# A change to a kernel

A Trainium2 kernel in raw Bass. Each change is traced through the code before it is run; then its result is given, and at the end why.

## The inputs

From the reference program:

~~~python
D_MODEL = 1024
BATCH = 1
SEQ = 256
DEPTH = 2
EPS = 1e-6
NEG_INF = -1e30
HEAD_DIM = 64
ATT_HEADS = 8
ATT_WIDTH = ATT_HEADS * HEAD_DIM
MOBA_BLOCK = 256
MOBA_TOPK = 3
MOBA_Q_CHUNK = 32
ROPE_THETA = 10000.0
CONV_WIDTH = 256
CONV_GROUPS = 4
CONV_KERNEL = 31
GLA_HEADS = 4
GLA_DK = 64
GLA_DV = 64
GLA_KWIDTH = GLA_HEADS * GLA_DK
GLA_VWIDTH = GLA_HEADS * GLA_DV
GLA_GATE_RANK = 16
GLA_TAU = 16.0
GLA_CHUNK = 64
MIX_WIDTH = ATT_WIDTH + CONV_WIDTH + GLA_VWIDTH
IN_WIDTH = 3 * ATT_WIDTH + 2 * CONV_WIDTH + 2 * GLA_KWIDTH + 2 * GLA_VWIDTH + GLA_GATE_RANK
D_FF = 2816
FFN_RES = 0.5
N_MOD = 9
DEPTH_2 = 4
N_MIXERS = 3
MEM_LEN = 256
DA_HEADS = 8
DA_QK_DIM = 64
DA_V_DIM = 2 * DA_QK_DIM
Q_BLOCK = 128
REL_BUCKETS = 32
REL_MAX_DIST = 128
HG_EXPAND = 128
HG_HEADS = D_MODEL // HG_EXPAND
HG_V_DIM = D_MODEL // HG_HEADS
HG_CHUNK = 64
SG_CHUNK = 128
SG_GROUPS = 8
SG_WIDTH = D_MODEL
SG_GROUP_DIM = SG_WIDTH // SG_GROUPS
CA_HEADS = 4
CA_HEAD_DIM = D_MODEL // CA_HEADS
def setup_inputs(seed=0):
    out = dict(first_inputs(seed))
    for name, value in second_inputs(seed + 1).items():
        if name != "x":
            out[name + "_2"] = value
    return out
def setup_inputs(seed=0):
    import zlib
    import numpy as np
    out = dict(_drawn_inputs(seed))
    spreads = {}
    factors = {'ffn1_norm': 2.807,
     'q_norm': 8.0,
     'k_norm': 8.0,
     'conv_b': 2.83,
     'conv_norm_g': 2.887,
     'conv_norm_b': 5.801,
     'gla_gate_b': 5.476,
     'gla_out_norm': 5.093,
     'ffn2_norm': 3.195,
     'norm_cross_2': 8.0,
     'norm_mem_2': 8.0,
     'norm_final_2': 2.819,
     'da_lk1_2': 3.573,
     'da_lk2_2': 6.297,
     'da_subln_2': 3.188,
     'hg_lower_bounds_2': 5.121,
     'hg_onorm_2': 6.033,
     'sg_vnorm_2': 8.0}
    for name, (base, spread) in spreads.items():
        noise = np.random.default_rng([zlib.crc32(name.encode()), seed]).standard_normal(out[name].shape)
        drawn = base * np.exp(spread * noise) if base else spread * noise
        out[name] = __import__('jax').numpy.asarray(drawn.astype(out[name].dtype))
    for name, factor in factors.items():
        out[name] = (out[name] * factor).astype(out[name].dtype)
    return out
~~~

## The kernel

This version passes the check below. Parts that the changes do not touch are left out, as marked.

~~~python
from contextlib import ExitStack
import numpy as np
import concourse.bass as bass
from concourse import mybir
F32 = mybir.dt.float32
F32R = mybir.dt.float32r
I32 = mybir.dt.int32
ALU = mybir.AluOpType
ACT = mybir.ActivationFunctionType
AX = mybir.AxisListType
P = 128
D = 1024
KT = D // P
S = 256
# ... lines 15 to 17 left out
DFF = 2816
STEPS = DFF // 256
# ... lines 20 to 22 left out
SLOTS = 4
UNIT = 2048
AHEAD = SLOTS - 1
# ... lines 26 to 43 left out
        at, n = CONST[name]
# ... lines 45 to 83 left out
    at = 0
# ... lines 85 to 95 left out
class Stage:
    def __init__(self, kind, i=None, gain=None, ready=None, bank=None, mod=None, source=None, free=None,
                 pos=None, reads=None, modnorm=None, units=None, src=None, name=None, l=None, mixer=None,
                 uses=None, ada=None, last=None, gn=None, heads=None, masked=None, pairs=None, tree=None,
                 rope=None, j=None, layer=None, n=None, h=None, early=False, late=None, add=None, defer=None, turn=None, then=None):
        self.kind = kind
        self.i, self.gain, self.ready, self.bank = i, gain, ready, bank
        self.mod, self.source, self.free, self.pos = mod, source, free, pos
        self.reads, self.modnorm, self.units, self.src = reads, modnorm, units, src
        self.name, self.l, self.mixer, self.uses = name, l, mixer, uses
        self.ada, self.last, self.gn, self.heads = ada, last, gn, heads
        self.masked, self.pairs, self.tree, self.rope = masked, pairs, tree, rope
        self.j, self.layer, self.n, self.h, self.early, self.late = j, layer, n, h, early, late
        self.add, self.defer, self.turn, self.then = add, defer, turn, then
class Unit:
    def __init__(self, pos, slot, use, read, what, cols=256, token_major=False, bank=True):
        self.pos, self.slot, self.use, self.read, self.bank = pos, slot, use, read, bank
        self.what, self.cols, self.token_major = what, cols, token_major
class Plan:
    def __init__(self):
        self.stream = []
        self.slot = 0
        self.uses = [0] * SLOTS
        self.reads = [0] * SLOTS
        self.stages = []
    def unit(self, src, size, what, cols=256, token_major=False, bank=True):
# ... lines 122 to 126 left out
        self.slot = (s + 1) % SLOTS
        return u
    def columns(self, w, c0, n, what, token_major=False, cols=256, bank=True):
        view = w.rearrange("(k p) m -> p k m", p=P)
        return [self.unit(view[:, :, c0 + 256 * i:c0 + 256 * i + cols], KT * cols, (what, i), cols, token_major, bank)
                for i in range(n)]
# ... lines 133 to 135 left out
        st = Stage(kind="ffn", uses=list(self.uses), reads=list(self.reads), pos=len(self.stream))
        st.slots = [(s + i) % SLOTS for i in range(SLOTS)]
# ... lines 138 to 145 left out
        self.slot = s
# ... lines 147 to 151 left out
def build(nc, a, out):
    ctx = ExitStack()
    with ctx:
        def sb(name, shape, dt=F32):
            return ctx.enter_context(nc.sbuf_tensor(name, shape, dt))
# ... lines 157 to 161 left out
        x = sb("x", [P, KT, S])
        hhi = sb("hhi", [P, KT, S], F32R)
        hlo = sb("hlo", [P, KT, S], F32R)
        mhi = sb("mhi", [P, KT, S], F32R)
# ... lines 166 to 173 stand in the diff
        silu_c = sb("silu_c", [P, KT])
        taps = sb("taps", [P, DEPTH1, 2, CONV_K])
        rstd = sb("rstd", [P, 2, S])
        cs = sb("cs", [P, 2, S])
# ... lines 178 to 181 left out
        W = sb("work", [P, 12800])
        ps = ctx.enter_context(nc.psum_tensor("ps", [P, 8, 512], F32))
        scratch = nc.dram_tensor("bias_rows", (P, 8, 384), F32, kind="Internal").ap()
        def const(name, rows=P):
            at, n = CONST[name]
            return con[0:rows, at:at + n]
        ident, ones, block = const("ident"), const("ones"), const("block")
# ... lines 189 to 195 stand in the diff
            if len(dims) == 2:
                return v.rearrange("p (a b) -> p a b", a=dims[0])
            if len(dims) == 3:
                return v.rearrange("p (a b c) -> p a b c", a=dims[0], b=dims[1])
            return v
        norm_x = work(0, KT, S)
        silu_a, product = work(2048, 2, S), work(2560, 2, S)
# ... lines 203 to 227 left out
        d_sq, d_rs = work(10496, 512), work(11008, 512)
        hq, hk, hf, hv = work(0, KT, S), work(2048, KT, S), work(4096, KT, S), work(6144, ST, D)
        h_A = work(8192, 8, 3 * P)
        h_sq, h_rs, h_gate = work(4096, 512), work(4608, 512), work(2048, KT, S)
# ... lines 232 to 238 stand in the diff
        hi_done = [sem(f"unit_hi{i}") for i in range(SLOTS)]
        lo_done = [sem(f"unit_lo{i}") for i in range(SLOTS)]
        used = [sem(f"unit_used{i}") for i in range(SLOTS)]
        read = [sem(f"bank_read{i}") for i in range(SLOTS)]
# ... lines 243 to 264 left out
        plan = Plan()
        stages = plan.stages
        tally = dict.fromkeys("add defer norm modnorm ffn gn heads masked pairs tree rope project out diff".split(), 0)
        def take(name, n=1):
            tally[name] += n
            return tally[name] - n
        last_use = [None]
        def norm(name, i, ready, bank, mod=None, source=None):
            st = Stage(kind="norm", i=take("norm"), gain=(name, KT * i), ready=ready, bank=bank, mod=mod,
                       source=source, free=last_use[0], pos=len(plan.stream), reads=list(plan.reads),
                       modnorm=take("modnorm", mod is not None))
            stages.append(st)
            return st
        def project(name, units, src="h", l=0):
            if src == "h":
                last_use[0] = units[-1]
            stages.append(Stage(kind="project", units=units, src=src, name=name, l=l, free=()))
            return units
# ... lines 283 to 294 left out
        stages.append(Stage(kind="prologue"))
        norm("norm_mem_2", 0, [(q["tok_copied"], p + 1) for p in range(4)], 4, source="mem")
        stages.append(Stage(kind="start"))
        ready = [(q["tok_copied"], p + 5) for p in range(4)]
        for l in range(DEPTH1):
            norm("ffn1_norm", l, ready, 2, mod=(l, 0))
            ready = ffn(a["ffn1_w_in"][l], a["ffn1_w_out"][l], mod=(l, 0), ada=((8, (4, 4) + 8 * (2,)), (52, 10 * (2,)))[l])
# ... lines 302 to 310 left out
            stages.append(Stage(kind="mix1", l=l, units=units, last=units[-1], gn=take("gn", 5), heads=take("heads", 8),
                                masked=take("masked", 8), pairs=take("pairs", 4), tree=take("tree"),
                                rope=take("rope", 4)))
            ready = out_project(a["mix_w_out"][l], mod=(l, 1))
# ... lines 315 to 327 stand in the diff
                units = project("diff", plan.columns(w, 0, 4, "dq") + plan.columns(w, D, 4, "dk")
                                + plan.columns(w, 2 * D, 4, "dv", token_major=True))
                stages.append(Stage(kind="diff", j=j, layer=i, units=units, last=units[-1], n=take("diff"),
                                    heads=take("heads", 8), masked=take("masked", 8), pairs=take("pairs", 4),
# ... lines 332 to 343 left out
            else:
                w = a["sg_w_in_2"][j]
                units = project("sgu", plan.columns(w, 0, 4, "su") + plan.columns(w, D, 4, "sv", token_major=True))
# ... lines 347 to 365 stand in the diff
        for st in stages:
# ... lines 367 to 373 stand in the diff
            for u in units:
                if u.bank:
                    need[u.slot] = u.read + 1
            return [(read[s], n) for s, n in need.items()]
# ... lines 378 to 381 left out
        def split_ahead(split):
            at = [0]
            last = {}
            def ahead(pos, far=AHEAD):
                while at[0] < n_stream and at[0] <= pos + far:
                    s, use, _, size = plan.stream[at[0]]
                    if last.get(s, -1) >= max(pos, 0):
                        return
                    split(s, use, size)
                    last[s] = at[0]
                    at[0] += 1
# ... lines 393 to 414 left out
        def rows2(v):
            return v.rearrange("p (a b) -> p a b", a=2)
# ... lines 417 to 421 left out
        def _(sp):
# ... lines 423 to 425 left out
            def stream(upto):
# ... lines 427 to 453 left out
            for st in stages:
# ... lines 455 to 487 left out
                elif st.kind == "ffn":
                    stream(st.pos + 2)
                    if st.ada:
                        u, per = st.ada
                        stream(st.pos + 2 + 4)
                        if st.i:
                            sp.wait_ge(q["norm_lo"], 8 * (st.h + 1))
# ... lines 495 to 500 left out
                elif st.kind in ("project", "mix1", "out"):
                    if st.kind == "project" and st.name == "diff":
                        d = next(t for t in stages if t.kind == "diff" and t.units is st.units)
                        sp.wait_ge(q["ffn_lo"], STEPS * (3 + d.layer) + 1)
# ... lines 505 to 508 left out
                    if st.kind == "project" and st.name == "sgu":
                        sp.wait_ge(q["ffn_lo"], STEPS * 5 + 1)
# ... lines 511 to 520 left out
        def _(pool):
            nc.gpsimd.memset(gate_w[96:128, :, :], 0.0).then_inc(q["pro_s"], 1)
            for s, use, _, size in plan.stream:
# ... lines 524 to 526 left out
                if use > 0:
                    pool.wait_ge(used[s], use)
                nc.gpsimd.tensor_tensor(wlo[:, s, 0:size], raw[:, s, 0:size], whi[:, s, 0:size].bitcast(F32),
                                        ALU.subtract).then_inc(lo_done[s], 1)
        @block_.scalar
        def _(act):
            f = nc.scalar.activation
            def round_hi(s, use, size):
                act.wait_ge(landed[s], 16 * (use + 1))
                if use > 0:
                    act.wait_ge(used[s], use)
                f(whi[:, s, 0:size], raw[:, s, 0:size], ACT.Copy).then_inc(hi_done[s], 1)
            ahead = split_ahead(round_hi)
            def prologue(st):
                for p in range(4):
                    act.wait_ge(q["tok_turned"], p + 1)
                    f(x[:, 2 * p:2 * p + 2, :], ps[:, 4 + p, :], ACT.Copy).then_inc(q["tok_copied"], 1)
                act.wait_ge(*PRO.at(0, "vec"))
                f(silu_c[:, :], col("c", 0, KT), ACT.Silu).then_inc(q["c_ready"], 1)
# ... lines 546 to 553 left out
            def start(st):
                for p in range(4):
                    act.wait_ge(q["tok_turned"], 4 + p + 1)
                    act.wait_ge(q["norm_t"], 8)
                    act.wait_ge(q["norm_sq"], 4)
                    f(x[:, 2 * p:2 * p + 2, :], ps[:, 4 + p, :], ACT.Copy).then_inc(q["tok_copied"], 1)
# ... lines 560 to 562 left out
            def norm(st):
                i = st.i
                log_exp_tables()
                if 8 * i > 0:
# ... lines 567 to 586 stand in the diff
                        l, n = st.mod
                        at = 72 * l + 8 * (3 * n) + k
                        f(hi[:, k, :], norm_x[:, k, :], ACT.Identity, bias=mods[:, at:at + 1]).then_inc(q["norm_hi"], 1)
                if i:
                    ahead(st.pos)
            def ffn(st):
                A, B, _, O1 = st.slots
# ... lines 594 to 607 stand in the diff
                ahead(ffn_pos(st, STEPS)[3] - 2, 2)
            COPIES = {
                "c_r": (ACT.Silu, 1.0, lambda i: c_r), "c_g": (ACT.Copy, 1.0, lambda i: c_g),
                "c_k": (ACT.Copy, 1.0, lambda i: c_k), "c_q": (ACT.Copy, 0.125, lambda i: c_q),
                "conv_g": (ACT.Sigmoid, 1.0, lambda i: conv_sig),
                "dq": (ACT.Copy, 0.125, lambda i: dq[:, 2 * i:2 * i + 2, :]),
                "dk": (ACT.Copy, 1.0, lambda i: dk[:, 2 * i:2 * i + 2, :]),
                "hq": (ACT.Silu, 1.0, lambda i: hq[:, 2 * i:2 * i + 2, :]),
# ... lines 616 to 622 stand in the diff
            def take_out(u):
                ahead(u.pos)
                name, i = u.what
# ... lines 626 to 628 left out
                if name == "hf":
                    f(hf[:, 2 * i:2 * i + 2, :], ps[:, u.slot, :], ACT.Sigmoid)
                    f(hk[:, 2 * i:2 * i + 2, :], ps[:, u.slot, :], ACT.Sigmoid, scale=-1.0).then_inc(read[u.slot], 1)
                    return
                func, scale, dst = COPIES[name]
                src = ps[:, u.slot, 0:256] if name == "c_g" else ps[:, u.slot, :]
                f(dst(i), src, func, scale=scale).then_inc(read[u.slot], 1)
            def project(st):
                for u in st.units:
                    take_out(u)
            def square(g, src, dst):
                f(dst, src, ACT.Square).then_inc(q["gn_sq"], 1)
            def root(g, bank, n, dst):
# ... lines 642 to 644 left out
                f(dst, ps[:, bank, :], ACT.Ln, bias=eps, scale=1.0 / n).then_inc(q["gn_ln"], 1)
                act.wait_ge(q["gn_ln"], g + 1)
                f(dst, dst, ACT.Exp, scale=-0.5).then_inc(q["gn_rs"], 1)
# ... lines 648 to 651 left out
            def mix1(st):
                us = st.units
                GA = 4 * st.l
                for n, u in enumerate(us):
                    take_out(u)
                    if n == 5:
# ... lines 658 to 663 left out
                        for k, (func, scale, bias) in enumerate(((ACT.Exp, -1.0, None), (ACT.Ln, 1.0, const("one")))):
                            act.wait_ge(q["gate_s"], GA + k + 1)
                            kw = {} if bias is None else {"bias": bias}
                            f(gate_abs, gate_abs, func, scale=scale, **kw).then_inc(q["gate_s"], 1)
                        act.wait_ge(q["gate_v"], 2 * st.l + 2)
                        f(c_f, gate_min, ACT.Exp, scale=1.0 / TAU).then_inc(q["gate_s"], 1)
# ... lines 670 to 683 left out
                f(conv_sq, ps[:, 5, :], ACT.Ln, bias=eps, scale=1.0 / HD).then_inc(q["conv_s"], 1)
                act.wait_ge(*Lane_conv_s(st.l, 2))
                f(conv_sq, conv_sq, ACT.Exp, scale=-0.5).then_inc(q["conv_s"], 1)
# ... lines 687 to 692 left out
                act.wait_ge(used[st.last.slot], st.last.use + 1)
                f(hhi[:, 4:6, :], conv_y, ACT.Copy).then_inc(q["conv_hi"], 1)
                for j in range(8 + 3):
# ... lines 696 to 701 left out
                    if 1 <= j <= 8:
# ... lines 703 to 706 left out
                        f(m_pt[:, (j - 1) % 2, :], ps[:, 6, 0:384], ACT.Copy).then_inc(q["turned"], 1)
# ... lines 708 to 716 left out
            def diff(st):
                for j in range(8 + 5):
# ... lines 719 to 738 left out
                    if j >= 6 and j % 2 == 0:
                        act.wait_ge(q["gn_out"], g + 1)
                        if pair == 0:
                            act.wait_ge(used[st.last.slot], st.last.use + 1)
                        f(hhi[:, 2 * pair:2 * pair + 2, :], d_sq, ACT.Copy).then_inc(q["values_hi"], 1)
            def hgrn_out(st):
                log_exp_tables()
                for pair in range(4):
# ... lines 747 to 753 left out
                    if pair == 0:
                        act.wait_ge(used[st.last.slot], st.last.use + 1)
                    f(hhi[:, 2 * pair:2 * pair + 2, :], h_sq, ACT.Copy).then_inc(q["tree_hi"], 1)
            def sgu(st):
# ... lines 758 to 764 left out
                f(stat[:, 0, 2:4], stat[:, 0, 0:2], ACT.Ln, bias=eps, scale=1.0 / D).then_inc(q["sgu_s"], 1)
                act.wait_ge(q["sgu_s"], 3)
                f(stat[:, 0, 4:6], stat[:, 0, 2:4], ACT.Exp, scale=-0.5).then_inc(q["sgu_s"], 1)
                for p in range(4):
                    act.wait_ge(q["sgu_v"], SG_V + 2 * p + 2)
                    if p == 0:
                        act.wait_ge(used[st.last.slot], st.last.use + 1)
                    f(hhi[:, 2 * p:2 * p + 2, :], s_t[:, p % 2, :], ACT.Copy).then_inc(q["sgu_hi"], 1)
            def cross(st):
                for j in range(4 + 3):
# ... lines 775 to 782 left out
                    if 1 <= j <= 4:
# ... lines 784 to 786 left out
                        f(x_pt[:, (j - 1) % 2, :], ps[:, 6, :], ACT.Copy).then_inc(q["turned"], 1)
                    if j >= 3:
                        h = j - 3
                        act.wait_ge(q["values_mm"], st.heads + h + 1)
                        if h == 0:
                            act.wait_ge(used[st.last.slot], st.last.use + 1)
                        f(hhi[:, 2 * h:2 * h + 2, :], ps[:, (7, 3)[h % 2], :], ACT.Copy).then_inc(q["values_hi"], 1)
# ... lines 794 to 796 left out
            def final(st):
# ... lines 798 to 808 left out
        def _(dve):
            v = nc.vector
            stt, tt, ts = v.scalar_tensor_tensor, v.tensor_tensor, v.tensor_scalar
            def take_lo(s, use, size):
# ... lines 813 to 815 left out
                if use > 0:
                    dve.wait_ge(used[s], use)
                tt(wlo[:, s, 0:size], raw[:, s, 0:size], whi[:, s, 0:size].bitcast(F32),
                   ALU.subtract).then_inc(lo_done[s], 1)
            ahead = split_ahead(take_lo)
            def pro(name, ins):
                ins.then_inc(q["pro_v"], 1)
                dve.wait_ge(*PRO.at(0, name))
# ... lines 824 to 830 stand in the diff
                    v.tensor_copy(taps[:, n // 2, n % 2, :], ps[:, 1, 32 * n:32 * n + CONV_K])
                v.memset(bias_cols[BUCKETS:BUCKETS + 1, :], NEG)
                pro("cols", v.tensor_copy(bias_cols[0:BUCKETS, :], ps[0:BUCKETS, 1, 128:136]))
                dve.wait_ge(q["misc_turned"], 2)
                pro("line", v.tensor_copy(bias_line[0:8, :], ps[0:8, 0, 0:384]))
                pro("pos", v.tensor_copy(angle, pos_i))
                pro("ang", ts(angle, angle, const("freq"), None, ALU.mult))
                turn = 2 * np.pi
# ... lines 839 to 895 left out
            def ada_columns(u0, u1, batch, bank):
                dve.wait_ge(q["ada_red"], u1)
# ... lines 898 to 904 stand in the diff
                dve.wait_ge(q["c_ready"], 1)
                dve.wait_ge(q["tok_turned"], 8)
# ... lines 907 to 910 left out
            def add_up(st):
                for p in range(1, 4 if st.add is not None else 1):
                    dve.wait_ge(q["norm_sq"], 4 * st.i + p + 1)
                    if p > 1:
# ... lines 915 to 922 stand in the diff
                name, at = st.gain
# ... lines 924 to 930 stand in the diff
                dve.wait_ge(q["norm_rs"], i + 1)
                hi, lo = (mhi, mlo) if st.source == "mem" else (hhi, hlo)
                def low(k):
                    shift = 0.0
                    if st.mod is not None:
                        c = 72 * l + 24 * n + k
                        shift = mods[:, c:c + 1]
                    dve.wait_ge(q["norm_hi"], 8 * i + k + 1)
                    stt(lo[:, k, :], norm_x[:, k, :], shift, hi[:, k, :].bitcast(F32), ALU.add, ALU.subtract)\
                        .then_inc(q["norm_lo"], 1)
                for k in range(KT):
                    g = gain[:, k:k + 1] if st.mod is not None else col(name, at + k)
                    stt(norm_x[:, k, :], x[:, k, :], g, rstd[:, 1, :], ALU.mult, ALU.mult).then_inc(q["norm_t"], 1)
                    if k and st.source != "final":
                        low(k - 1)
                if st.source == "final":
                    return
                low(KT - 1)
                if i:
                    ahead(st.pos)
            def ffn(st):
                lo0 = STEPS * st.i
                A, B, _, O1 = st.slots
# ... lines 954 to 959 stand in the diff
                        dve.wait_ge(q["ffn_lo"], lo0 + j)
                    tt(product, silu_a, rows2(ps[:, B, :]), ALU.mult).then_inc(read[B], 1)
                    ahead(o1 if j else pb + 1, AHEAD if j < STEPS - 1 else 2)
                    dve.wait_ge(q["ffn_hi"], lo0 + j + 1)
                    tt(glo[:, :, :], product, ghi[:, :, :].bitcast(F32), ALU.subtract).then_inc(q["ffn_lo"], 1)
# ... lines 965 to 972 left out
                if st.mod:
# ... lines 974 to 977 left out
                    ts(scale_out[:, :], mods[:, c:c + 8], 0.5, None, ALU.mult).then_inc(q["ffn_scale"], 1)
                    dve.wait_ge(q["ffn_scale"], st.i + 1)
                for p in range(4):
                    if p < 3:
                        dve.wait_ge(q["ffn_out"], 3 * st.i + p + 1)
                    else:
                        dve.wait_ge(used[B], st.uses[B] + STEPS + 1)
# ... lines 985 to 993 left out
            def outp(st):
                for n, u in enumerate(st.units):
                    ahead(u.pos)
                    dve.wait_ge(*product_of(u))
                    if st.mod:
                        l, k3 = st.mod
                        for t in range(2):
                            k = 2 * n + t
                            c = 72 * l + 8 * (3 * k3 + 2) + k
                            m = stt(x[:, k, :], ps[:, u.slot, 256 * t:256 * t + 256], mods[:, c:c + 1], x[:, k, :],
                                    ALU.mult, ALU.add)
# ... lines 1005 to 1010 stand in the diff
                "xv": lambda i: xv[:, :, 256 * i:256 * i + 256],
            }
            def take_out(u):
# ... lines 1014 to 1021 left out
                if name in COPIES:
                    dve.wait_ge(*product_of(u))
                    v.tensor_copy(COPIES[name](i), rows2(ps[:, u.slot, :])).then_inc(read[u.slot], 1)
            def project(st):
                for u in st.units:
                    take_out(u)
            def scaled(g, src, gain_col, dst, rs):
                dve.wait_ge(q["gn_rs"], g + 1)
                stt(dst, src, gain_col, rs, ALU.mult, ALU.mult).then_inc(q["gn_out"], 1)
# ... lines 1031 to 1071 left out
            def mix1(st):
# ... lines 1073 to 1146 left out
                def source(h, L):
# ... lines 1148 to 1225 left out
            def tree8(st):
                dve.wait_ge(q["mix_f"], MIX_F[0] + 16 + 4)
                def source(h, L):
# ... lines 1229 to 1234 left out
            def hgrn_out(st):
                for pair in range(4):
# ... lines 1237 to 1244 left out
                    tt(hlo[:, 2 * pair:2 * pair + 2, :], rows2(h_sq), hhi[:, 2 * pair:2 * pair + 2, :].bitcast(F32),
                       ALU.subtract).then_inc(q["tree_lo"], 1)
            def sgu(st):
                dve.wait_ge(q["aux_in"], 48)
                tt(s_w, s_w, const("tril").unsqueeze(1).broadcast_to([P, 8, P]), ALU.mult).then_inc(q["sgu_v"], 1)
# ... lines 1250 to 1277 left out
            def cross(st):
                for j in range(4 + 3):
# ... lines 1280 to 1294 left out
                    if j >= 3:
                        h = j - 3
                        dve.wait_ge(q["values_hi"], st.pairs + h + 1)
                        tt(hlo[:, 2 * h:2 * h + 2, :], rows2(ps[:, (7, 3)[h % 2], :]),
                           hhi[:, 2 * h:2 * h + 2, :].bitcast(F32), ALU.subtract).then_inc(q["values_lo"], 1)
# ... lines 1300 to 1304 left out
        def _(pe):
            mm = nc.tensor.matmul
            def turn(dst, src):
# ... lines 1308 to 1312 left out
            def product(dst, w, xh, xl, first, last):
                wh, wl = w
                mm(dst, wh, xh, start=first, stop=False)
                mm(dst, wh, xl, start=False, stop=False)
                return mm(dst, wl, xh, start=False, stop=last)
            def tiles(slot, cols=256):
# ... lines 1319 to 1328 stand in the diff
                                   skip_group_check=True)
                return o
            def unit(u, src, h, extra=()):
                weights(u)
                if u.read > 0:
                    pe.wait_ge(read[u.slot], u.read)
                for e in extra:
                    pe.wait_ge(*e)
                if src == "mem":
                    pe.wait_ge(q["norm_lo"], 8)
                xh, xl = h_parts(src)
                th, tl = tiles(u.slot, u.cols)
                if src == "h" and not u.token_major and u.cols == 2 * P:
                    both(u.slot, th, tl, h).then_inc(used[u.slot], 1)
                    return
                for m in range(u.cols // P if not u.token_major else ST):
                    for k in range(KT):
                        if src == "h" and h is not None and m == 0:
                            pe.wait_ge(q["norm_lo"], 8 * h + k + 1)
# ... lines 1348 to 1356 left out
                o.then_inc(used[u.slot], 1)
# ... lines 1358 to 1376 left out
            def prologue(st):
# ... lines 1378 to 1388 left out
                turn(ps[0:BUCKETS, 1, 128:136], bias_rows[0:8, :]).then_inc(q["misc_turned"], 1)
# ... lines 1390 to 1392 left out
            def start(st):
                pe.wait_ge(q["token_in"], 16)
                turn_tokens(1)
# ... lines 1396 to 1402 stand in the diff
                        pe.wait_ge(read[st.bank], st.reads[st.bank])
                if st.add is not None:
                    pe.wait_ge(q["norm_add"], 3 * st.add + 3)
                    for k in range(2):
                        o = mm(ps[:, st.bank, 0:S], ones, norm_x[:, k, :], start=k == 0, stop=k == 1)
                for p in range(4 if st.add is None else 0):
                    pe.wait_ge(q["norm_sq"], 4 * st.i + p + 1)
                    for k in (2 * p, 2 * p + 1):
                        o = mm(ps[:, st.bank, 0:S], ones, norm_x[:, k, :], start=k == 0, stop=k == KT - 1)
                o.then_inc(q["norm_ss"], 1)
# ... lines 1413 to 1418 stand in the diff
                    pe.wait_ge(lo_done[slot], U[slot] + n + 1)
                def ab(slot, n, first=False):
                    weights_of(slot, n)
                    if not (isinstance(n, int) and R[slot] + n == 0):
# ... lines 1423 to 1435 stand in the diff
                    for t, slot in enumerate((O0, O1)):
                        weights_of(slot, n)
                        for m in range(KT):
                            w = (whi[:, slot, P * m:P * m + P], wlo[:, slot, P * m:P * m + P])
                            dst = ps[:, 4 + m // 2, 256 * (m % 2):256 * (m % 2) + 256]
                            for i, (a_, b_) in enumerate(((w[0], ghi), (w[0], glo), (w[1], ghi))):
                                o = mm(dst, a_, b_[:, t, :], start=first and t == 0 and i == 0 and m % 2 == 0,
# ... lines 1443 to 1448 stand in the diff
                    ab(B, n + 1)
                    outs(n, first)
# ... lines 1451 to 1459 left out
                pe.wait_ge(q["ffn_lo"], lo0 + STEPS)
                for slot in (A, B):
                    weights_of(slot, STEPS)
                for m in range(KT):
                    dst = ps[:, 4 + m // 2, 256 * (m % 2):256 * (m % 2) + 256]
                    for t, slot in enumerate((A, B)):
# ... lines 1466 to 1469 left out
                        if m == KT - 1:
                            o.then_inc(used[slot], 1)
                    if m in (1, 3, 5):
                        o.then_inc(q["ffn_out"], 1)
            def project(st):
                for n, u in enumerate(st.units):
                    unit(u, st.src, st.h, st.free if n == 0 else ())
                    if n == 0 and st.late:
                        norm(st.late, True)
            def group_sum(g, bank, src, what):
                pe.wait_ge(q["gn_sq"], g + 1)
                mm(ps[:, bank, :], what, src, start=True, stop=True).then_inc(q["gn_ss"], 1)
# ... lines 1482 to 1638 left out
            def cross(st):
                for w_, c in all_read(st.units):
                    pe.wait_ge(w_, c)
                for j in range(4 + 3):
                    if j < 4:
                        J = st.heads + j
                        pe.wait_ge(q["exped"], J - 1)
# ... lines 1646 to 1652 stand in the diff
                        turn_probs(st.heads + j - 2, src, (0, 256, 128, 384))
                    if j >= 3:
                        h = j - 3
# ... lines 1656 to 1666 left out
            def final(st):
                pe.wait_ge(q["norm_t"], 8 * n_norms)
# ... lines 1669 to 1674 left out
            run = dict(prologue=prologue, start=start, norm=norm, ffn=ffn, project=project, mix1=mix1, diff=diff,
                       tree8=tree8, hgrn_out=hgrn_out, sgu=sgu, cross=cross, out=outp, final=final)
            for st in stages:
                run[st.kind](st)
# ... lines 1679 to 1685 stand in the diff
        arrays[f"in_{name}"] = array
        aps[name] = nc.dram_tensor(f"in_{name}", array.shape, mybir.dt.from_np(array.dtype),
                                   kind="ExternalInput").ap()
# ... lines 1689 to 1692 left out
~~~

## The check

Each version is built for the chip and then run in the instruction-level simulator with its race detector on. The run must end, and the outputs must be finite and agree with the reference within bounds. A version can fail by a data race, a semaphore race, a deadlock, NaN or inf, wrong values, a read of memory that it has not written, or a refusal by the build. The simulator fills memory that was never written with NaN and refuses most reads of bytes that still belong to an earlier tile.

## Change 1, to the kernel above

~~~diff
--- before.py
+++ after.py
@@ -166,8 +166,11 @@
         mlo = sb("mlo", [P, KT, S], F32R)
         ghi = sb("ghi", [P, 2, S], F32R)
         glo = sb("glo", [P, 2, S], F32R)
+        fhi = sb("fhi", [P, KT, S], F32R)
+        flo = sb("flo", [P, KT, S], F32R)
         con = sb("con", [P, N_RESIDENT])
-        vec = sb("vec", [P, 4, P])
+        vec = sb("vec", [P, 380])
+        VEC = (0, 128, 236, 308)
         mods = sb("mods", [P, 2 * N_MOD * KT])
         gain = sb("gain", [P, KT])
         scale_out = sb("scale_out", [P, KT])
@@ -189,7 +192,7 @@
         eps = const("eps")
         def col(name, i=0, n=1):
             tile, at = ROWS[name]
-            return vec[:, tile, at + i:at + i + n]
+            return vec[:, VEC[tile] + at + i:VEC[tile] + at + i + n]
         def work(at, *dims):
             n = int(np.prod(dims))
             v = W[:, at:at + n]
@@ -232,7 +235,6 @@
         su, sv = work(0, KT, S), work(2048, ST, D)
         s_wT, s_bias, s_w, s_t = work(4096, 8, P), work(5120, 8, P), work(6144, 8, P), work(7168, 2, 512)
         s_junk = work(8192, D)
-        xk_early = work(11776, 4, S)
         xk, xv, xq = work(2048, KT, S), work(4096, ST, D), work(6144, KT, S)
         x_p, x_pt = work(8192, 2, 512), work(9216, 2, 512)
         landed = [sem(f"unit_landed{i}") for i in range(SLOTS)]
@@ -315,13 +317,7 @@
             norm("ffn2_norm", l, ready, 4, mod=(l, 2))
             ready = ffn(a["ffn2_w_in"][l], a["ffn2_w_out"][l], mod=(l, 2), ada=(32, 10 * (2,)) if l == 0 else None)
         for i in range(DEPTH2):
-            wkv = a["ca_w_kv_2"][i]
-            pos = len(plan.stream)
-            keys = plan.columns(wkv, 0, 2, "xk")
-            st = norm("norm_mix_2", i, ready, 4)
-            st.early, st.add, st.pos = True, take("add"), pos
-            keys = project("cross", keys, src="mem")
-            stages[-1].late = st
+            norm("norm_mix_2", i, ready, 2)
             j = i // 3
             if i % 3 == 0:
                 w = a["da_w_in_2"][j]
@@ -347,19 +343,22 @@
                 stages.append(Stage(kind="sgu", units=units, last=units[-1]))
                 w_out = a["sg_w_out_2"][j]
             ready = out_project(w_out)
-            pos = len(plan.stream)
-            kunits = plan.columns(wkv, 512, 2, "xk2")
+            wkv = a["ca_w_kv_2"][i]
+            kunits = project("cross", plan.columns(wkv, 0, 2, "xk"), src="mem")
             st = norm("norm_cross_2", i, ready, 4)
-            st.early, st.add, st.pos = True, take("add"), pos
-            kunits = keys + project("cross", kunits, src="mem")
+            st.early = True
+            kunits = kunits + project("cross", plan.columns(wkv, 512, 2, "xk2"), src="mem")
             stages[-1].late = st
             vunits = project("cross", plan.columns(wkv, D, 4, "xv", token_major=True), src="mem")
             qunits = project("cross", plan.columns(a["ca_w_q_2"][i], 0, 4, "xq"))
             stages.append(Stage(kind="cross", units=kunits + vunits + qunits, last=qunits[-1], heads=take("heads", 4),
                                 pairs=take("pairs", 4)))
             ready = out_project(a["ca_w_o_2"][i])
-            norm("norm_ffn_2", i, ready, 4)
+            out_stage = stages[-1]
+            out_stage.then = norm("norm_ffn_2", i, ready, 4)
+            out_stage.then.defer, out_stage.then.add = take("defer"), take("add")
             ready = ffn(a["ffn_w_gu_2"][i], a["ffn_w_down_2"][i])
+            stages[-1].defer, stages[-1].late = out_stage.then.defer, out_stage.then
         norm("norm_final_2", 0, ready, 2, source="final")
         stages.append(Stage(kind="final"))
         current = None
@@ -367,7 +366,10 @@
             if st.kind == "norm" and st.source is None:
                 current = st.i
             st.h = current
-        n_norms = sum(st.kind == "norm" for st in stages)
+        scaled_norms = [st for st in stages if st.kind == "norm" and st.defer is None]
+        for turn, st in enumerate(scaled_norms):
+            st.turn = turn
+        n_norms = len(scaled_norms)
         n_stream = len(plan.stream)
         def all_read(units):
             need = {}
@@ -567,20 +569,24 @@
                     act.wait_ge(q["norm_lo"], 8 * i)
                 for p in range(4):
                     act.wait_ge(*st.ready[p])
+                    if st.defer is not None:
+                        name, at = st.gain
+                        for k in (2 * p, 2 * p + 1):
+                            f(fhi[:, k, :], x[:, k, :], ACT.Copy, scale=col(name, at + k)).then_inc(q["norm_hi"], 1)
                     f(norm_x[:, 2 * p:2 * p + 2, :], x[:, 2 * p:2 * p + 2, :], ACT.Square).then_inc(q["norm_sq"], 1)
-                if st.early:
+                if st.early or st.defer is not None:
                     ahead(st.pos)
                 act.wait_ge(q["norm_ss"], i + 1)
                 f(rstd[:, 0, :], ps[:, st.bank, 0:S], ACT.Ln, bias=eps, scale=1.0 / D).then_inc(q["norm_ln"], 1)
                 act.wait_ge(q["norm_ln"], i + 1)
                 f(rstd[:, 1, :], rstd[:, 0, :], ACT.Exp, scale=-0.5).then_inc(q["norm_rs"], 1)
-                if st.source == "final":
+                if st.source == "final" or st.defer is not None:
                     return
                 if st.free and st.source is None:
                     act.wait_ge(used[st.free.slot], st.free.use + 1)
                 hi = mhi if st.source == "mem" else hhi
                 for k in range(KT):
-                    act.wait_ge(q["norm_t"], 8 * i + k + 1)
+                    act.wait_ge(q["norm_t"], 8 * st.turn + k + 1)
                     if st.mod is None:
                         f(hi[:, k, :], norm_x[:, k, :], ACT.Copy).then_inc(q["norm_hi"], 1)
                     else:
@@ -594,14 +600,20 @@
                 for j in range(STEPS):
                     pa, pb, o0, o1 = ffn_pos(st, j)
                     ahead(pa)
-                    act.wait_ge(used[A], st.uses[A] + j + 1)
-                    if st.reads[B] + j > 0:
-                        act.wait_ge(read[B], st.reads[B] + j)
-                    f(silu_a, ps[:, A, :], ACT.Silu).then_inc(read[A], 1)
+                    if st.defer is not None:
+                        act.wait_ge(read[A], st.reads[A] + j + 1)
+                        f(silu_a, silu_a, ACT.Silu).then_inc(q["ffn_silu"], 1)
+                    else:
+                        act.wait_ge(used[A], st.uses[A] + j + 1)
+                        if st.reads[B] + j > 0:
+                            act.wait_ge(read[B], st.reads[B] + j)
+                        f(silu_a, ps[:, A, :], ACT.Silu).then_inc(read[A], 1)
                     ahead(pb)
                     if j:
                         ahead(o1, AHEAD if j < STEPS - 1 else 2)
                     act.wait_ge(read[B], st.reads[B] + j + 1)
+                    if st.defer is not None:
+                        act.wait_ge(q["ffn_prod"], STEPS * st.defer + j + 1)
                     if st.uses[O1] + j > 0:
                         act.wait_ge(used[O1], st.uses[O1] + j)
                     f(ghi[:, :, :], product, ACT.Copy).then_inc(q["ffn_hi"], 1)
@@ -616,7 +628,7 @@
                 "hgate": (ACT.Silu, 1.0, lambda i: h_gate[:, 2 * i:2 * i + 2, :]),
                 "su": (ACT.Gelu, 1.0, lambda i: su[:, 2 * i:2 * i + 2, :]),
                 "sv": (ACT.Gelu, 1.0, lambda i: sv[:, :, 256 * i:256 * i + 256]),
-                "xk": (ACT.Copy, 1.0, lambda i: xk_early[:, 2 * i:2 * i + 2, :]),
+                "xk": (ACT.Copy, 1.0, lambda i: xk[:, 2 * i:2 * i + 2, :]),
                 "xk2": (ACT.Copy, 1.0, lambda i: xk[:, 2 * i + 4:2 * i + 6, :]),
                 "xq": (ACT.Copy, 0.0625, lambda i: xq[:, 2 * i:2 * i + 2, :]),
             }
@@ -824,7 +836,7 @@
             def prologue(st):
                 dve.wait_ge(q["rows_turned"], 1)
                 for t, n in enumerate((128, 105, 72, 72)):
-                    m = v.tensor_copy(vec[:, t, 0:n], ps[:, 0, 128 * t:128 * t + n])
+                    m = v.tensor_copy(vec[:, VEC[t]:VEC[t] + n], ps[:, 0, 128 * t:128 * t + n])
                 pro("vec", m)
                 dve.wait_ge(q["misc_turned"], 1)
                 for n in range(4):
@@ -898,7 +910,7 @@
                 for l in range(DEPTH1):
                     a0, a1 = max(2 * u0, 72 * l), min(2 * u1, 72 * (l + 1))
                     if a0 < a1:
-                        m = tt(mods[:, a0:a1], ps[:, bank, a0:a1], vec[:, 2 + l, a0 - 72 * l:a1 - 72 * l], ALU.add)
+                        m = tt(mods[:, a0:a1], ps[:, bank, a0:a1], vec[:, VEC[2 + l] + a0 - 72 * l:VEC[2 + l] + a1 - 72 * l], ALU.add)
                 m.then_inc(q["ada_col"], 1)
                 dve.wait_ge(q["ada_col"], batch)
             def start(st):
@@ -915,8 +927,19 @@
                         dve.wait_ge(q["norm_add"], 3 * st.add + p - 1)
                     tt(norm_x[:, 0:2, :], norm_x[:, 0:2, :], norm_x[:, 2 * p:2 * p + 2, :], ALU.add)\
                         .then_inc(q["norm_add"], 1)
+            def low_of_x(st, p):
+                name, at = st.gain
+                for k in (2 * p, 2 * p + 1):
+                    dve.wait_ge(q["norm_hi"], 8 * st.i + k + 1)
+                    stt(flo[:, k, :], x[:, k, :], col(name, at + k), fhi[:, k, :].bitcast(F32), ALU.mult, ALU.subtract)\
+                        .then_inc(q["norm_lo"], 1)
             def norm(st):
                 i = st.i
+                if st.defer is not None:
+                    low_of_x(st, 3)
+                    add_up(st)
+                    ahead(st.pos)
+                    return
                 add_up(st)
                 if st.early:
                     ahead(st.pos)
@@ -924,7 +947,7 @@
                 if st.mod is not None:
                     l, n = st.mod
                     sc = 72 * l + 8 * (3 * n + 1)
-                    dve.wait_ge(q["norm_t"], 8 * i)
+                    dve.wait_ge(q["norm_t"], 8 * st.turn)
                     stt(gain[:, :], mods[:, sc:sc + 8], 1.0, col(name, at, KT), ALU.add, ALU.mult)\
                         .then_inc(q["norm_gain"], 1)
                     dve.wait_ge(q["norm_gain"], st.modnorm + 1)
@@ -954,6 +977,26 @@
                 for j in range(STEPS):
                     pa, pb, o0, o1 = ffn_pos(st, j)
                     ahead(pb)
+                    if st.defer is not None:
+                        dve.wait_ge(used[A], st.uses[A] + j + 1)
+                        if j == 0:
+                            dve.wait_ge(q["norm_rs"], st.late.i + 1)
+                        n = STEPS * st.defer + j
+                        if n:
+                            dve.wait_ge(q["ffn_prod"], n)
+                        root = rstd[:, 1:2, :].broadcast_to([P, 2, S])
+                        tt(silu_a, rows2(ps[:, A, :]), root, ALU.mult).then_inc(read[A], 1)
+                        dve.wait_ge(used[B], st.uses[B] + j + 1)
+                        dve.wait_ge(q["ffn_lo"], lo0 + j)
+                        tt(product, rows2(ps[:, B, :]), root, ALU.mult).then_inc(read[B], 1)
+                        dve.wait_ge(read[B], st.reads[B] + j + 1)
+                        dve.wait_ge(q["ffn_silu"], n + 1)
+                        tt(product, product, silu_a, ALU.mult).then_inc(q["ffn_prod"], 1)
+                        ahead(o1 if j else pb + 1, AHEAD if j < STEPS - 1 else 2)
+                        dve.wait_ge(q["ffn_hi"], lo0 + j + 1)
+                        dve.wait_ge(q["ffn_prod"], n + 1)
+                        tt(glo[:, :, :], product, ghi[:, :, :].bitcast(F32), ALU.subtract).then_inc(q["ffn_lo"], 1)
+                        continue
                     dve.wait_ge(read[A], st.reads[A] + j + 1)
                     dve.wait_ge(used[B], st.uses[B] + j + 1)
                     if lo0 + j > 0:
@@ -1005,6 +1048,8 @@
                     else:
                         m = tt(x[:, 2 * n:2 * n + 2, :], x[:, 2 * n:2 * n + 2, :], rows2(ps[:, u.slot, :]), ALU.add)
                     m.then_inc(read[u.slot], 1)
+                    if st.then and n:
+                        low_of_x(st.then, n - 1)
             COPIES = {
                 "c_v": lambda i: c_v, "mv": lambda i: mv[:, :, 256 * i:256 * i + 256],
                 "dv": lambda i: dv[:, :, 256 * i:256 * i + 256], "hv": lambda i: hv[:, :, 256 * i:256 * i + 256],
@@ -1319,10 +1364,11 @@
                 return [t[:, slot, 0:KT * cols].rearrange("p (k m) -> p k m", k=KT) for t in (whi, wlo)]
             def h_parts(src):
                 return (mhi, mlo) if src == "mem" else (hhi, hlo)
-            def both(slot, th, tl, h):
+            def both(slot, th, tl, h, src=(hhi, hlo)):
+                hi, lo = src
                 for k in range(KT):
                     pe.wait_ge(q["norm_lo"], 8 * h + k + 1)
-                    for i, (w, x_) in enumerate(((th, hhi), (th, hlo), (tl, hhi))):
+                    for i, (w, x_) in enumerate(((th, hi), (th, lo), (tl, hi))):
                         for m in range(2):
                             o = mm(ps[:, slot, 256 * m:256 * m + 256], w[:, k, P * m:P * m + P], x_[:, k, :],
                                    start=k == 0 and i == 0 and m == 0, stop=k == KT - 1 and i == 2 and m == 1,
@@ -1396,7 +1442,7 @@
                 for u in range(0, 8, 2):
                     ada_pair(u, u // 2 % 2, 3)
             def norm(st, late=False):
-                if st.early and not late:
+                if (st.early or st.defer is not None) and not late:
                     return
                 if st.bank < SLOTS:
                     if st.reads[st.bank] > 0:
@@ -1413,6 +1459,7 @@
             def ffn(st):
                 U, R = st.uses, st.reads
                 A, B, O0, O1 = st.slots
+                hi, lo = (hhi, hlo) if st.defer is None else (fhi, flo)
                 lo0 = STEPS * st.i
                 def weights_of(slot, n):
                     pe.wait_ge(hi_done[slot], U[slot] + n + 1)
@@ -1423,13 +1470,13 @@
                         pe.wait_ge(read[slot], R[slot] + n)
                     th, tl = tiles(slot)
                     if first:
-                        both(slot, th, tl, st.h).then_inc(used[slot], 1)
+                        both(slot, th, tl, st.h, (hi, lo)).then_inc(used[slot], 1)
                         return
                     for m in range(2):
                         for k in range(KT):
                             c = slice(P * m, P * m + P)
-                            o = product(ps[:, slot, 256 * m:256 * m + 256], (th[:, k, c], tl[:, k, c]), hhi[:, k, :],
-                                        hlo[:, k, :], k == 0, k == KT - 1)
+                            o = product(ps[:, slot, 256 * m:256 * m + 256], (th[:, k, c], tl[:, k, c]), hi[:, k, :],
+                                        lo[:, k, :], k == 0, k == KT - 1)
                     o.then_inc(used[slot], 1)
                 def outs(n, first=False):
                     pe.wait_ge(q["ffn_lo"], n + (lo0 + 1))
@@ -1443,6 +1490,8 @@
                                        stop=False, skip_group_check=True)
                         o.then_inc(used[slot], 1)
                 ab(A, 0, first=True)
+                if st.defer is not None:
+                    norm(st.late, True)
                 ab(B, 0)
                 def step(n, first=False):
                     ab(A, n + 1)
@@ -1646,7 +1695,7 @@
                         for t in range(ST):
                             for k in range(2):
                                 o = mm(ps[:, (4, 0)[j % 2], 256 * t:256 * t + 256], xq[:, 2 * j + k, P * t:P * t + P],
-                                       (xk_early if j < 2 else xk)[:, 2 * j + k, :], start=k == 0, stop=k == 1)
+                                       xk[:, 2 * j + k, :], start=k == 0, stop=k == 1)
                         o.then_inc(q["scores_mm"], 1)
                     if 2 <= j <= 5:
                         src = [x_p[:, j % 2, P * n:P * n + P] for n in range(4)]
@@ -1679,7 +1728,7 @@
 def kernel(**inputs):
     import concourse.bacc as bacc
     from concourse.bass_utils import run_bass_kernel_spmd
-    nc = bacc.Bacc("TRN2", target_bir_lowering=False, num_devices=1)
+    nc = bacc.Bacc("TRN2", target_bir_lowering=False, num_devices=1, dynamic_dma_scratch_size=512)
     arrays, aps = {}, {}
     for name, value in list(inputs.items()) + [("constants", shape_constants())]:
         array = np.ascontiguousarray(value)
~~~

### Trace

1. The hunks in order.
   - Buffers: new `fhi`, `flo` (8 KiB per partition each, F32R). `vec` goes from [P,4,128] to [P,380], with offsets 0, 128, 236, 308; `col` follows.
   - `xk_early` (work 11776) goes.
   - Plan: `norm_mix_2` moves to bank 2 as an ordinary norm. The "xk" units move behind the mixer's out stage. `norm_cross_2` stays early but loses `add`. `norm_ffn_2` becomes deferred (`defer`, `add`, `then`, `late`).
   - Counts: `turn` and `n_norms` cover scaled norms only.
   - ACT norm: writes `fhi`, returns early, and counts `norm_t` by `turn`.
   - ACT ffn: Silu in place on `silu_a`; uses `ffn_silu` and `ffn_prod`. "xk" copies into `xk`.
   - DVE: `vec` offsets, `low_of_x`, deferred norm, deferred ffn branch, `low_of_x` inside `outp`.
   - PE: `both` takes a source; the deferred norm is skipped and then run late in `ffn`; scores read `xk`.
   - Build: `dynamic_dma_scratch_size=512`.

2. Space. `fhi` and `flo` add 16384 B per partition. `vec` falls from 2048 B to 1520 B, saving 528. If the scratch was the 16 KiB that the Trainium skill gives for the SBUF carveout, it saves 15872. The sum is 16384 − 528 − 15872 = −16 B, so the new layout needs no more than the old. That scratch holds the rings of GpSimd-issued DMAs. The printed Pool body issues only `memset` and `tensor_tensor`; its three omitted lines cannot be judged.

3. `vec` layout. Pieces of 128, 105, 72 and 72 columns start at 0, 128, 236 and 308 and end at 128, 233, 308 and 380. None overlap. `ada_columns` reads `VEC[2 + l] + a0 - 72 * l`, at most 72 columns. Clean.

4. Counts by norm. `norm_sq`, `norm_ss`, `norm_ln`, `norm_rs`, `norm_hi` and `norm_lo` still use `i`. A deferred norm gives 8 `norm_hi` (two per p), 4 `norm_sq`, and 8 `norm_lo`: pairs 0, 1, 2 from `outp` at n = 1, 2, 3, and pair 3 from `norm`. It gives no `norm_t`, and the printed waits on that semaphore use `8 * st.turn` or `8 * n_norms`, where `n_norms` is now the scaled count. The wait for 8 in `start` follows the memory norm, turn 0. `norm_add` gives three per `add`, now only for deferred norms; PE waits for `3 * st.add + 3`. Consistent.

5. Can `outp` and ACT wait on each other? At n = 1 DVE adds, increments `read`, then waits for `norm_hi` 8i+2. ACT must leave its own out stage and pass `st.ready[0]`. If that follows the add of unit 0, it is already met; the `ready` list is built in omitted lines.
   ACT's out-stage `ahead` reaches at most three positions past the last unit, and the furthest `used` it needs is that of unit 1. PE's unit 1 needs `lo_done`; whichever engine owns it, DVE's share was split by its `ahead` at n = 0, which covers four positions. After pair 0, ACT's p = 1 needs the add of unit 1, which precedes `low_of_x(…, 0)`. At n = 3 DVE waits for pair 2, whose add preceded it. No cycle.

6. `fhi` and `flo`. First write: ACT, after the add of each pair. First PE read: `both`, which waits for `norm_lo` `8 * h + k + 1`; `st.h` is the deferred norm's i, as its `source` is None. DVE writes `flo` after `norm_hi`, so the hi half is ordered as well. Rewriting `fhi` one layer on: ACT waits for `norm_lo` `8 * i`, which orders it after DVE's old reads. Readiness of the new out stage lies behind PE's old ffn matmuls. The scale of the ACT Copy is a [P,1] column; the Trainium skill allows pointer scales on ACTIVATE. Whether the builder restricts them for Copy is not printed.

7. Late sum on PE. Sequence: `ab(A, 0, first=True)`, `norm(st.late, True)`, `ab(B, 0)`. The sum waits for `norm_add`, which DVE gives before entering ffn. ACT performs `ahead(st.pos)` before waiting for `norm_ss`, so A's hi half exists; DVE's `ahead(st.pos)` also precedes its ffn. The sum goes to bank 4, which `outs` also writes. Could `outs(0)` overwrite it under ACT's Ln? `outs(0)` waits for `ffn_lo`, behind `ffn_hi`, `ffn_prod` and DVE's wait for `norm_rs`, which follows that Ln. The bank is free by then.

8. Deferred ffn, j = 0, `defer` 0. DVE waits for `used[A]` and `norm_rs`, writes `silu_a`, and increments `read[A]`. ACT waits for `read[A]` reads+1, applies Silu, `ffn_silu` = 1. DVE waits for `used[B]`, writes `product`, `read[B]`; then waits for its own `read[B]` and for `ffn_silu` 1; multiplies, `ffn_prod` = 1. ACT waits for both, writes `ghi`. DVE waits for `ffn_hi` and `ffn_prod`, writes `glo`. Each `tensor_tensor` has at most one PSUM input; `root` is SBUF with a step of 0 over 2.
   - j = 5: `silu_a` is rewritten after `ffn_prod` 5, which ended its last read. `product` is rewritten after `ffn_lo` lo0+5, behind both ACT's and DVE's reads.
   - j = 10: `ffn_prod` reaches 11, so the next deferred ffn starts at n = 11 with a wait for 11. Consistent.
   - PE's `ab(A, j+1)` needs `read[A]` R+j+1, given by DVE's first operation of step j. ACT's silu step no longer needs B, so ACT reaches `ahead(pb)` before DVE must have B. No cycle.
   - ACT's dropped `read[B]` wait protected the old `silu_a`; the `ffn_prod` wait replaces it.
   - `ffn_silu` and `ffn_prod` have to exist in `q`, whose definition is omitted. `defer` already stands in the printed `tally` and `Stage`, so the scaffolding predates the diff.

9. `norm_x` and `rstd`. The squares in `norm_x` are folded by DVE only after `norm_sq` 4i+p+1, and each later fold waits for `norm_add`. PE reads after the third. The next norm's ACT square comes after `norm_ss`. `rstd` is rewritten only by the following norm, whose readiness follows all ffn steps. DVE's ffn adds into `x` follow `add_up`'s wait for 4i+4 and all `norm_hi`, so ACT has finished reading `x`.

10. Moved "xk". It now writes work 2048–3072, where `h_gate` and `sv` lie. ACT presumably waits for the unit's product, as DVE does; that line is omitted. PE makes it after the out stage, which waited for the mixer's last lo half. The old "xk2" copy already wrote the neighbouring half at that point. Every column of `xk` is filled: 0–3 by "xk", 4–7 by "xk2".

11. `norm_cross_2`, early without `add`: PE sums all eight tiles in `norm(late)`, after the first "xk2" unit. ACT and DVE run `ahead(st.pos)`, with pos at that unit, before waiting on the sum. The furthest split needs `used` of the second "xk" unit, which PE reaches without the norm. Closed.

12. `norm_mix_2` in bank 2: PE waits for `read[2]` at the planned count. Projection units that could write bank 2 first wait for `norm_lo`, later than ACT's Ln. Closed.

13. Weighing. No traced place fails. The riskiest new access is DVE's rewrite of `silu_a` in a shared ACT/DVE loop, closed by `dve.wait_ge(q["ffn_prod"], n)`; next is bank 4, closed by the `norm_rs` wait. Scaling after the projections is algebraically the same norm, with the hi/lo split kept. What remains open is in omitted or builder lines: the names in `q`, the pointer scale on Copy, and the small scratch. The forecast is a pass.

Verdict before the run: it passes the check (chance of passing: 80 in 100).

### Result

The version deadlocked.

~~~text
DeadlockException: Deadlock detected!
simulate(): machine quiescent with 6 timeline(s) still parked — deadlock:
  Core 0: ACT waits for DVE, DVE waits for ACT.
  The program has branches, so an instruction said to be still to come may never run.
  Core 0: ACT is stuck at I-3547 (Activation, kernel.py:605): bank_read2 (Sem118) is 26 and must be >= 27. DVE I-8912 (TensorTensor, kernel.py:988) would add 1, but comes 3 instructions after I-8908, where DVE is stuck; 45 more instructions would add to it.
  Core 0: DVE is stuck at I-8908 (EventSemaphore, just before kernel.py:830): unit_hi2 (Sem106) is 60 and must be >= 61. ACT I-3550 (Activation, kernel.py:540) would add 1, but comes 2 instructions after I-3547, where ACT is stuck; 66 more instructions would add to it.
  Core 0: PL is stuck at I-26934 (EventSemaphore, just after kernel.py:524): barrier_Pool_Activation_PE_DVE_SP_gather (Sem96) is 0 and must be >= 4. ACT I-26925 (Drain, just after kernel.py:814) would add 1, but comes 1088 instructions after I-3547, where ACT is stuck; 3 more instructions would add to it.
  Core 0: PE is stuck at I-18472 (EventSemaphore, just before kernel.py:1360): unit_hi2 (Sem106) is 60 and must be >= 61. ACT I-3550 (Activation, kernel.py:540) would add 1, but comes 2 instructions after I-3547, where ACT is stuck; 66 more instructions would add to it.
  ... the rest is left out
~~~

## Trying a fix

The uncut lines show ACT at 605, the deferred `f(silu_a, silu_a, ACT.Silu)`, wanting `bank_read2` 27. DVE's line 988, `tt(silu_a, ...)`, gives it, but DVE is stuck before 830 on `unit_hi2` 61, likely the hi wait in `take_lo`. So A is slot 2. DVE calls `ahead(pb)` first. Its reach of three, one past ACT's `ahead(pa)`, takes in A's next unit. ACT rounds that unit only in its own `ahead(pb)`, after the Silu. PE starves on the same `unit_hi2`. The new ACT wait on `read[A]` set this off; step 8 missed that DVE splits before giving it. The repair tried here gives `read[A]` before DVE asks for that hi half. Moving DVE's call keeps ACT's order; the undeferred branch keeps its own, where ACT needs no such read.

~~~diff
--- before.py
+++ after.py
@@ -977,5 +977,4 @@
                 for j in range(STEPS):
                     pa, pb, o0, o1 = ffn_pos(st, j)
-                    ahead(pb)
                     if st.defer is not None:
                         dve.wait_ge(used[A], st.uses[A] + j + 1)
@@ -987,4 +986,5 @@
                         root = rstd[:, 1:2, :].broadcast_to([P, 2, S])
                         tt(silu_a, rows2(ps[:, A, :]), root, ALU.mult).then_inc(read[A], 1)
+                        ahead(pb)
                         dve.wait_ge(used[B], st.uses[B] + j + 1)
                         dve.wait_ge(q["ffn_lo"], lo0 + j)
@@ -998,4 +998,5 @@
                         tt(glo[:, :, :], product, ghi[:, :, :].bitcast(F32), ALU.subtract).then_inc(q["ffn_lo"], 1)
                         continue
+                    ahead(pb)
                     dve.wait_ge(read[A], st.reads[A] + j + 1)
                     dve.wait_ge(used[B], st.uses[B] + j + 1)
~~~

DVE now gives `read[A]` with only A's product, the root and earlier products behind it. The current A and B units were split by `ahead` calls made before the step. ACT can then pass Silu and round A's next unit, so DVE's moved call ends. No count or buffer changes. Later deferred steps never ran, so a hidden race or value fault is possible, and `ffn_pos` is not printed; a pass remains likelier. Chance of passing: 77 in 100.

The patched version passed the check.

The pass confirms that the order was the fault and that no second one lay behind it in the simulator; the patched version was not run on a chip. The patch cures the cycle and gives up DVE's split ahead of the `silu_a` product. "one past ACT's `ahead(pa)`" fits steps after the first; in step 0, `last.get(s, -1) >= max(pos, 0)` stops ACT. Both positions and the forecast's split claim rest on the omitted `ffn_pos`. The hi wait itself stands in left-out lines of `take_lo`; the message places it, by the semaphore `unit_hi2` and the line that follows.

## Why change 1 failed

The rule, from the code and the message: an engine must not wait for a split which the other makes only after this engine's later increment. Before the change ACT read bank A itself after PE's `used[A]`, so its `ahead(pb)` needed nothing from DVE's current step, and DVE could open with its own. A chip would hang likewise (not run): the Trainium skill calls the ScalarE and VectorE queues strict FIFO, and neither semaphore has another source in time.

The trace in hindsight. Step 8 went wrong. It began the DVE step at `dve.wait_ge(used[A], st.uses[A] + j + 1)` and called the `read[A]` increment "DVE's first operation of step j". The `ahead(pb)` before the branch comes first and can block on ACT's `hi_done`. Step 8 also claimed that ACT reaches `ahead(pb)` before DVE must have B. That is false here: ACT's Silu waits for `read[A]`, which DVE gives only after its own `ahead(pb)`, so ACT never gets there. The unit in question was the next one of A.

Running `split_ahead` at pb, in the stream order that PE's calls suggest, shows it: a position within its reach falls on A's slot, last use pa < pb, so the split proceeds.

"No cycle" in step 8 and "No traced place fails" in step 13 are therefore false. Steps 5 and 11 did run the lookahead for other stages; the same was not done for this loop. The sum in step 2 recounts to −16 B correctly. The patched version leaves the rest of step 8's handshake as traced, and it passed.

To carry over. When a change makes one engine wait for another inside a loop where both call a lookahead helper, run the helper's positions and guard for each call, and place its hidden waits in the engine's order against the new increment.
